# A change to a kernel

A Trainium2 kernel in Tile. Each change is traced through the code before it is run; then its result is given, and at the end why.

## The inputs

From the reference program:

~~~python
D_MODEL = 1024
BATCH = 1
SEQ = 512
DEPTH = 1
N_HEADS = 16
N_KV_HEADS = 2
GROUP = N_HEADS // N_KV_HEADS
HEAD_DIM = 64
WINDOW = 128
BLOCK = 128
ATTN_SCALE = 1.0 / math.sqrt(HEAD_DIM)
NEG_INF = -1e30
POOL_WINDOWS = (2, 4, 8, 16)
N_POOL_GROUPS = len(POOL_WINDOWS)
POOL_GROUP = 128
POOL_W = N_POOL_GROUPS * POOL_GROUP
Q_W = N_HEADS * HEAD_DIM
KV_W = N_KV_HEADS * HEAD_DIM
IN_W = Q_W + 2 * KV_W + POOL_W + 2 * D_MODEL
SPLITS = (Q_W, Q_W + KV_W, Q_W + 2 * KV_W, Q_W + 2 * KV_W + POOL_W, Q_W + 2 * KV_W + POOL_W + D_MODEL)
PEER_HEADS = 8
N_KEYS = 128
N_EXPERTS = N_KEYS * N_KEYS
D_KEY = 256
D_HALF = D_KEY // 2
PEER_TOPK = 16
PEER_CHUNK = 128
EPS = 1e-5
MIX_WIDTH = D_MODEL
ATTN_WIDTH = MIX_WIDTH // 2
ATTN_HEADS = ATTN_WIDTH // HEAD_DIM
SGU_WIDTH = MIX_WIDTH - ATTN_WIDTH
SGU_GROUP_DIM = 64
SGU_GROUPS = SGU_WIDTH // SGU_GROUP_DIM
SGU_CHUNK = 128
DILATED_PATTERNS = ((128, 1), (512, 4), (2048, 16))
BLOCK_Q = 128
ROPE_THETA = 500000.0
def setup_inputs(seed=0):
    out = dict(first_inputs(seed))
    for name, value in second_inputs(seed + 1).items():
        if name != "x":
            out[name + "_2"] = value
    return out
def setup_inputs(seed=0):
    import zlib
    import numpy as np
    out = dict(_drawn_inputs(seed))
    spreads = {}
    factors = {'attn_sinks': 5.386, 'sgu_ln_gain_2': 6.123, 'sgu_ln_bias_2': 33.727}
    for name, (base, spread) in spreads.items():
        noise = np.random.default_rng([zlib.crc32(name.encode()), seed]).standard_normal(out[name].shape)
        drawn = base * np.exp(spread * noise) if base else spread * noise
        out[name] = __import__('jax').numpy.asarray(drawn.astype(out[name].dtype))
    for name, factor in factors.items():
        out[name] = (out[name] * factor).astype(out[name].dtype)
    return out
~~~

## The kernel

This version passes the check below. Parts that the changes do not touch are left out, as marked.

~~~python
from contextlib import ExitStack
import numpy as np
import concourse.bass as bass
import concourse.tile as tile
from concourse import mybir
from concourse._compat import with_exitstack
F32 = mybir.dt.float32
F32R = mybir.dt.float32r
BF16 = mybir.dt.bfloat16
I32 = mybir.dt.int32
U32 = mybir.dt.uint32
AF = mybir.ActivationFunctionType
OP = mybir.AluOpType
AX = mybir.AxisListType
PSUM = bass.MemoryType.PSUM
S = 512
D = 1024
NT = S // 128
ND = D // 128
NEG = -1e30
NPARK = 68
NLEAD = 3
INV_FREQ = [1.0, 0.1939227432012558, 0.03760603070259094, 0.007292664609849453,
            0.0014142135623842478, 0.00027424818836152554, 5.3182957344688475e-05, 1.0313385246263351e-05]
TWO_PI = [6.28125, 0.0019378662109375, -2.562999725341797e-06, 3.968374517882012e-09]
PI_LO = 3.1415925
def row_bcast(ap, n):
    return bass.AP(tensor=ap.tensor, offset=ap.offset, ap=[[0, 128], [1, n]])
@with_exitstack
def body(ctx: ExitStack, tc: tile.TileContext, A: dict, out: bass.AP):
    nc = tc.nc
    V, SC, PE, GP, SY = nc.vector, nc.scalar, nc.tensor, nc.gpsimd, nc.sync
    const = ctx.enter_context(tc.tile_pool(name="const", bufs=1, reuse_waits="tile"))
    sm = ctx.enter_context(tc.tile_pool(name="sm", bufs=8, reuse_waits="tile"))
    ident = const.tile([128, 128], F32, name="ident")
    b_in = const.tile([128, 30], F32, name="b_in")
    pool_scale = const.tile([128, 4], F32, name="pool_scale")
    eps = const.tile([128, 2], F32, name="eps")
    V.memset(eps[:, 0:1], 1e-5)
    V.memset(eps[:, 1:2], 1e-6)
    def sqrt_ahead(after):
        w = sm.tile([128, 1], F32, name="warm", bufs=1)
        SC.activation(w, after, AF.Square)
        SC.activation(w, w, AF.Sqrt)
    sqrt_ahead(eps[:, 0:1])
    gn = ctx.enter_context(tc.tile_pool(name="gn", bufs=2, reuse_waits="tile"))
    def gain(name):
        g = gn.tile([128, D], F32, name="gain", tag="gain")
        SY.dma_start(g, row_bcast(A[name], D))
        return g
    def f(ap):
        return ap.bitcast(F32)
    def rstd_newton(var, which):
        w = sm.tile([128, 4], F32, name="nw")
        x, y, a, r = [w[:, k:k + 1] for k in range(4)]
        V.tensor_scalar(x, var, (1e-5, 1e-6)[which], None, op0=OP.add)
        V.tensor_scalar(a.bitcast(U32), x.bitcast(U32), 1, None, op0=OP.logical_shift_right)
        V.tensor_scalar(y.bitcast(U32), a.bitcast(U32), -1.0, 1597463007.0, op0=OP.mult, op1=OP.add)
        for c in (-3.0, -12.0, -768.0):
            V.scalar_tensor_tensor(a, x, y, y, op0=OP.mult, op1=OP.mult)
            V.scalar_tensor_tensor(y, a, c, y, op0=OP.add, op1=OP.mult)
        V.tensor_scalar(r, y, -1.0 / 8192.0, None, op0=OP.mult)
        return r
    def rstd_of(ss, n, which):
        sd = sm.tile([128, 1], F32, name="sd")
        SC.activation(sd, ss, AF.Sqrt, bias=eps[:, which:which + 1], scale=1.0 / n)
        r = sm.tile([128, 1], F32, name="rs")
        V.reciprocal(r, sd)
        return r
    def sumsq(junk_pool, x, n, scale=1.0):
        junk = junk_pool.tile([128, n], BF16, name="junk", tag="junk", bufs=1)
        ss = sm.tile([128, 1], F32, name="ss")
        SC.activation(junk, x, AF.Square, scale=scale, accum_out=ss)
        return ss
    def split_psum(ps, hi, lo, scale=None):
        if scale is None:
            SC.activation(hi, ps, AF.Copy)
            V.tensor_tensor(lo, ps, f(hi), op=OP.subtract)
        else:
            SC.activation(hi, ps, AF.Copy, scale=scale)
            V.scalar_tensor_tensor(lo, ps, scale, f(hi), op0=OP.mult, op1=OP.subtract)
    wps = []
    def wload(src, shape):
        pool = wps[-1]
        raw = pool.tile(shape, F32, name="wraw", tag="wraw", bufs=3)
        SY.dma_start(raw, src)
        hi = pool.tile(shape, F32R, name="whi", tag="whi")
        SC.activation(hi, raw, AF.Copy)
        lo = pool.tile(shape, F32R, name="wlo", tag="wlo")
        V.tensor_tensor(lo, raw, f(hi), op=OP.subtract)
        return hi, lo
    def mm3(ps, ah, al, bh, bl, start, stop):
        PE.matmul(ps, lhsT=ah, rhs=bh, start=start, stop=False)
        PE.matmul(ps, lhsT=ah, rhs=bl, start=False, stop=False)
        PE.matmul(ps, lhsT=al, rhs=bh, start=False, stop=stop)
    def to_feature(pst, xs_of, hi, lo, tiles=range(NT), nd=ND):
        for t in tiles:
            xs = xs_of(t)
            sl = slice(t * 128, (t + 1) * 128)
            for c in range(nd // 4):
                ps = pst.tile([128, 4, 128], F32, name="tr", tag="tr")
                for k in range(4):
                    d = 4 * c + k
                    PE.transpose(ps[:, k, :], xs[:, d * 128:(d + 1) * 128], ident)
                split_psum(ps, hi[:, 4 * c:4 * c + 4, sl], lo[:, 4 * c:4 * c + 4, sl])
    def fm_block(ps, wh, wl, xh, xl, nk):
        for k in range(nk):
            mm3(ps, wh[:, k, :], wl[:, k, :], xh[:, k, :], xl[:, k, :], k == 0, k == nk - 1)
    def halves(mm_pool, srcs, xh, xl, fill, parts=(0, 1)):
        ws = [wload(src, [128, ND, 128]) for src in srcs]
        pss = [mm_pool.tile([128, S], F32, name="mm", tag="mm") for _ in srcs]
        for part in parts:
            sl = slice(part * 256, part * 256 + 256)
            if part == parts[1]:
                fill()
            for (wh, wl), ps in zip(ws, pss):
                fm_block(ps[:, sl], wh, wl, xh[:, :, sl], xl[:, :, sl], ND)
        return pss
    def whole(x):
        return lambda k, sl: x[:, k, sl]
    def token_major(pools, wname, cols, nk, xh, xl, sink, lead=1, group=2, order=range(NT)):
        for n, c in enumerate(cols):
            pss = {t: p.tile([128, 512], F32, name="mm", tag="mm") for t, p in zip(order, pools)}
            kp0 = 0
            while kp0 < nk // 2:
                size = lead if n == 0 and kp0 == 0 else 1
                if kp0 + group >= nk // 2:
                    size = group
                kps = range(kp0, min(kp0 + size, nk // 2))
                ws = {kp: wload(A[wname][c, kp], [128, 2, 512]) for kp in kps}
                for t in order:
                    sl = slice(t * 128, (t + 1) * 128)
                    for kp in kps:
                        wh, wl = ws[kp]
                        for kk in range(2):
                            k = 2 * kp + kk
                            mm3(pss[t], xh(k, sl), xl(k, sl), wh[:, kk, :], wl[:, kk, :],
                                k == 0, k == nk - 1)
                    if kps[-1] == nk // 2 - 1:
                        sink(c, t, pss[t])
                kp0 = kps[-1] + 1
    with ExitStack() as st:
        wps.append(st.enter_context(tc.tile_pool(name="wpa", bufs=3, reuse_waits="tile")))
        ft = st.enter_context(tc.tile_pool(name="ft", bufs=2, reuse_waits="tile"))
        zq = st.enter_context(tc.tile_pool(name="zq", bufs=1, reuse_waits="tile"))
        sgp = st.enter_context(tc.tile_pool(name="sgp", bufs=1, reuse_waits="tile"))
        pmm = st.enter_context(tc.tile_pool(name="pmm", bufs=3, space=PSUM, reuse_waits="tile"))
        pst = st.enter_context(tc.tile_pool(name="pst", bufs=2, space=PSUM, reuse_waits="tile"))
        xh = ft.tile([128, ND, S], F32R, name="xh", tag="fh")
        xl = ft.tile([128, ND, S], F32R, name="xl", tag="fl")
        poh = zq.tile([128, 4, S], F32R, name="poh")
        pol = zq.tile([128, 4, S], F32R, name="pol")
        first = {}
        with ExitStack() as s1:
            wk = s1.enter_context(tc.tile_pool(name="wkn", bufs=2, reuse_waits="tile"))
            xts = []
            for t in range(NT):
                xt = wk.tile([128, D], F32, name="xt", bufs=4)
# ... lines 159 to 163 left out
            def xs_of(t):
                xt = xts[t]
                r = rstd_of(sumsq(wk, xt, D), D, 0)
                xs = wk.tile([128, D], F32, name="xs")
                V.scalar_tensor_tensor(xs, xt, r, g_mix, op0=OP.mult, op1=OP.mult)
                return xs
# ... lines 170 to 174 left out
        def zblock(blk):
            if blk in first:
                return first.pop(blk)
            wh, wl = wload(A["w_in"][blk], [128, ND, 128])
            ps = pmm.tile([128, S], F32, name="mm", tag="mm")
            fm_block(ps, wh, wl, xh, xl, ND)
            return ps
        with ExitStack() as s1:
            psc = s1.enter_context(tc.tile_pool(name="psc", bufs=1, space=PSUM, reuse_waits="tile"))
            zp = s1.enter_context(tc.tile_pool(name="zp", bufs=1, reuse_waits="tile"))
            mask = zp.tile([128, 256], F32, name="mask")
            SY.dma_start(mask, A["mask_swa"])
            sink = zp.tile([128, 16], F32, name="sink")
            SY.dma_start(sink, row_bcast(A["attn_sinks"], 16))
            recip = zp.tile([128, 4, 16], F32, name="recip")
            SY.dma_start(recip, A["pool_recip"])
            qT = zp.tile([128, 8, S], F32, name="qT")
            kT = zp.tile([128, S], F32, name="kT")
            vT = zp.tile([128, S], F32, name="vT")
            vtok = zp.tile([128, NT, 128], F32, name="vtok")
# ... lines 195 to 201 left out
            tps = pst.tile([128, 4, 128], F32, name="tr", tag="tr")
# ... lines 203 to 205 left out
            with ExitStack() as s2:
                wk = s2.enter_context(tc.tile_pool(name="wkp", bufs=2, reuse_waits="tile"))
                wgr = wk.tile([128, 4, 128], F32, name="wgr", bufs=1)
                SY.dma_start(wgr, A["w_pool_grp"])
                wgh = wk.tile([128, 4, 128], F32R, name="wgh", bufs=1)
                wgl = wk.tile([128, 4, 128], F32R, name="wgl", bufs=1)
                split_psum(wgr, wgh, wgl)
                for j in range(4):
                    ps = zblock(10 + j)
                    p = wk.tile([128, 16 + S], F32, name="pz")
# ... lines 216 to 218 left out
                    for lv in range(j + 1):
                        nx = wk.tile([128, 16 + S], F32, name="pw")
# ... lines 221 to 223 left out
                    ad = wk.tile([128, S], F32, name="pad", bufs=1)
# ... lines 225 to 227 left out
                    ah = wk.tile([128, S], F32R, name="pah", bufs=1)
                    al = wk.tile([128, S], F32R, name="pal", bufs=1)
                    split_psum(ad, ah, al)
                    ps = psc.tile([128, S], F32, name="sc", tag="sc", bufs=2)
                    mm3(ps, wgh[:, j, :], wgl[:, j, :], ah, al, True, True)
                    split_psum(ps, poh[:, j, :], pol[:, j, :], pool_scale[:, j:j + 1])
            att = s1.enter_context(tc.tile_pool(name="att", bufs=2, reuse_waits="tile"))
            oh = ft.tile([128, ND, S], F32R, name="oh", tag="fh")
            ol = ft.tile([128, ND, S], F32R, name="ol", tag="fl")
            for i in range(NT):
                nk = 1 if i == 0 else 2
                k0 = (i + 1 - nk) * 128
                o = att.tile([128, D], F32, name="otok", bufs=1)
                for g in range(2):
                    sl = slice(64 * g, 64 * g + 64)
                    mx = sm.tile([128, 8], F32, name="mx")
                    sb = att.tile([128, 8, 256], F32, name="sb")
                    for h in range(8):
                        if h % 2 == 0:
                            sp2 = psc.tile([128, 2, 256], F32, name="sc", tag="sc", bufs=2)
# ... lines 248 to 254 left out
                    m = sm.tile([128, 8], F32, name="m")
                    V.tensor_tensor(m, mx, sk, op=OP.max)
                    es = sm.tile([128, 8], F32, name="es")
                    V.tensor_tensor(es, sk, m, op=OP.subtract)
                    SC.activation(es, es, AF.Exp)
                    nm = sm.tile([128, 8], F32, name="nm")
                    V.tensor_scalar(nm, m, -1.0, None, op0=OP.mult)
                    sums = sm.tile([128, 8], F32, name="sums")
# ... lines 263 to 267 left out
                    po = psc.tile([128, 8, 64], F32, name="pv", tag="pv")
                    for hp in range(4):
                        tp = pst.tile([128, 4, 128], F32, name="tr", tag="tr")
                        pt = att.tile([128, 4, 128], F32, name="pt")
# ... lines 272 to 288 left out
                for c in range(2):
                    tp = pst.tile([128, 4, 128], F32, name="tr", tag="tr")
# ... lines 291 to 295 left out
            for c in range(8):
                for w in range(2):
                    blk = 14 + 8 * w + c
                    ps = zblock(blk)
                    s_ = sgp.tile([128, S], F32, name=f"sg{w}{c}")
                    SC.activation(s_, ps, AF.Sigmoid, bias=b_in[:, blk:blk + 1])
                    gates.append(s_)
        resid = ctx.enter_context(tc.tile_pool(name="resid", bufs=1, side="right", reuse_waits="tile"))
        hres = resid.tile([128, NT, D], F32, name="hres")
        for t in range(NT):
            SY.dma_start(hres[:, t, :], A["x"][t * 128:(t + 1) * 128, :])
        with ExitStack() as s1:
            pmx = s1.enter_context(tc.tile_pool(name="pmx", bufs=2, space=PSUM, reuse_waits="tile"))
            mh = ft.tile([128, ND, S], F32R, name="mh", tag="fh")
            ml = ft.tile([128, ND, S], F32R, name="ml", tag="fl")
            for c in range(8):
                sg = gates[2 * c:2 * c + 2]
                wh, wl = wload(A["w_attn_up"][c], [128, ND, 128])
                ps = pmm.tile([128, S], F32, name="mm", tag="mm")
# ... lines 315 to 317 left out
                ps = pmm.tile([128, S], F32, name="mm", tag="mm")
# ... lines 319 to 322 left out
            def to_h(c, t, ps):
                sl = slice(c * 512, (c + 1) * 512)
                V.tensor_tensor(hres[:, t, sl], hres[:, t, sl], ps, op=OP.add)
            sqrt_ahead(sg[0][:, 0:1])
            token_major([pmm] * 3 + [pmx], "w_o", range(2), ND, whole(mh), whole(ml), to_h)
    with ExitStack() as st:
        wp = st.enter_context(tc.tile_pool(name="wpb", bufs=4, reuse_waits="tile"))
        wps.append(wp)
        keep = st.enter_context(tc.tile_pool(name="keep", bufs=1, reuse_waits="tile"))
        dram = st.enter_context(tc.tile_pool(name="dram", bufs=1, space=bass.MemoryType.DRAM))
        hp = st.enter_context(tc.tile_pool(name="hp", bufs=4, reuse_waits="tile"))
        gt = st.enter_context(tc.tile_pool(name="gt", bufs=4, reuse_waits="tile"))
        psh = st.enter_context(tc.tile_pool(name="psh", bufs=2, space=PSUM, reuse_waits="tile"))
        TD = S - 128
        TG = 16
        NG = TD // TG
        wdr = dram.tile([NG, 128, 128, TG], F32, name="wdr")
        park = dram.tile([max(NPARK, 1), 128, TD], F32, name="park")
        gff = gain("g_ffn")
        io = keep.tile([128, 128], F32, name="io")
        SY.dma_start(io, row_bcast(A["iota"], 128))
        xtok = keep.tile([128, D], F32, name="xtok")
        ix = keep.tile([128, 128], I32, name="ix")
        gw0 = keep.tile([128, 128], F32, name="gw0")
        xh = keep.tile([128, ND, S], F32R, name="x2h")
        xl = keep.tile([128, ND, S], F32R, name="x2l")
        mix = ExitStack()
        pmm = mix.enter_context(tc.tile_pool(name="pmm2", bufs=2, space=PSUM, reuse_waits="tile"))
        with ExitStack() as s1:
            wk = s1.enter_context(tc.tile_pool(name="wk2", bufs=2, reuse_waits="tile"))
            pst = s1.enter_context(tc.tile_pool(name="pst2", bufs=2, space=PSUM, reuse_waits="tile"))
            def xs_of(t):
                xt = hres[:, t, :]
                r = rstd_of(sumsq(wk, xt, D), D, 0)
                xs = xtok if t == 0 else wk.tile([128, D], F32, name="xs")
                V.scalar_tensor_tensor(xs, xt, r, gff, op0=OP.mult, op1=OP.mult)
                return xs
            to_feature(pst, xs_of, xh, xl, (0, 1))
            first = halves(pmm, [A["w_query"][0], A["w_query"][1]], xh, xl,
                           lambda: to_feature(pst, xs_of, xh, xl, (2, 3)))
        def h_block(n):
            uh, ul = wload(A["u_cols"][n], [128, ND, 128])
            ps = psh.tile([128, TD], F32, name="hps", tag="hps")
            fm_block(ps, uh, ul, xh[:, :, 128:], xl[:, :, 128:], ND)
            hg = hp.tile([128, TD], F32, name="hg", tag="hg")
            SC.activation(hg, ps, AF.Gelu)
            return hg
        def park_blocks():
            for n in range(NPARK):
                SY.dma_start(park[n], h_block(NLEAD + n))
                yield
        def gather_steps():
            a = keep.tile([128, 128], F32, name="ga")
            for h in range(8):
                hs = slice(16 * h, 16 * h + 16)
                for s_ in range(16 * h, 16 * h + 16):
                    u = gt.tile([128, D], F32, name="gu", tag="gu")
                    GP.indirect_dma_start(out=u, out_offset=None, in_=A["u_experts"],
                                          in_offset=bass.IndirectOffsetOnAxis(ap=ix[:, s_:s_ + 1], axis=0))
                    V.tensor_tensor_reduce(out=u, in0=u, in1=xtok, scale=1.0, scalar=0.0,
                                           op0=OP.mult, op1=OP.add, accum_out=a[:, s_:s_ + 1])
                    yield
                SC.activation(a[:, hs], a[:, hs], AF.Gelu)
                V.tensor_tensor(a[:, hs], a[:, hs], gw0[:, hs], op=OP.mult)
                for s_ in range(16 * h, 16 * h + 16):
                    v = gt.tile([128, D], F32, name="gv", tag="gu")
                    GP.indirect_dma_start(out=v, out_offset=None, in_=A["v_experts"],
                                          in_offset=bass.IndirectOffsetOnAxis(ap=ix[:, s_:s_ + 1], axis=0))
                    V.scalar_tensor_tensor(hres[:, 0, :], v, a[:, s_:s_ + 1], hres[:, 0, :],
                                           op0=OP.mult, op1=OP.add)
                    yield
        parks = park_blocks()
        gathers = gather_steps()
        def spread(gen, n):
            for _ in range(n):
                next(gen, None)
        with mix as s1:
            rt = s1.enter_context(tc.tile_pool(name="rt", bufs=1, reuse_waits="tile"))
            psc = s1.enter_context(tc.tile_pool(name="psc2", bufs=2, space=PSUM, reuse_waits="tile"))
            psw = s1.enter_context(tc.tile_pool(name="psw", bufs=2, space=PSUM, reuse_waits="tile"))
            sv = rt.tile([128, NT, 16, 16], F32, name="sv")
            si = rt.tile([128, NT, 16, 16], U32, name="si")
            def top16(vals, idx, src, work):
                V.max(vals[:, 0:8], src)
                V.max_index(idx[:, 0:8], vals[:, 0:8], src)
                V.match_replace(work, vals[:, 0:8], src, -3.0e38)
                V.max(vals[:, 8:16], work)
                V.max_index(idx[:, 8:16], vals[:, 8:16], work)
            for hp_ in range(16):
                if hp_ < len(first):
                    ps = first[hp_]
                else:
                    wh, wl = wload(A["w_query"][hp_], [128, ND, 128])
                    ps = pmm.tile([128, S], F32, name="mm", tag="mm")
                    fm_block(ps, wh, wl, xh, xl, ND)
                q2 = rt.tile([128, S], F32, name="q2", bufs=2)
                SC.activation(q2, ps, AF.Copy)
                sk = rt.tile([128, 128], F32, name="sk", bufs=2)
                SY.dma_start(sk, A["sub_keys"][hp_])
                ps = psc.tile([128, NT, 128], F32, name="sc", tag="sc")
                for t in range(NT):
                    PE.matmul(ps[:, t, :], lhsT=q2[:, t * 128:(t + 1) * 128], rhs=sk)
                sc = rt.tile([128, NT, 128], F32, name="rsc", bufs=3)
                SC.activation(sc, ps, AF.Copy)
                if hp_ % 2:
                    spread(parks, 1)
                for t in range(NT):
                    tmp = rt.tile([128, 128], F32, name="rtmp", bufs=2)
                    top16(sv[:, t, hp_, :], si[:, t, hp_, :], sc[:, t, :], tmp)
            for t in range(NT):
                sif = rt.tile([128, 16, 16], BF16, name="sif", bufs=2)
                V.tensor_copy(sif, si[:, t])
                fv = rt.tile([128, 8, 16], F32, name="fv", bufs=2)
                fi = rt.tile([128, 8, 16], U32, name="fi", bufs=2)
                sp_ = sv[:, t].rearrange("p (h w) a -> p h w a", w=2)
                cand = rt.tile([128, 8, 112], F32, name="cand", bufs=2)
                V.tensor_tensor(cand[:, :, 0:64].rearrange("p h (a b) -> p h a b", b=16),
                                sp_[:, :, 0, 0:4, None].to_broadcast([128, 8, 4, 16]),
                                sp_[:, :, 1, None, :].to_broadcast([128, 8, 4, 16]), op=OP.add)
                V.tensor_tensor(cand[:, :, 64:112].rearrange("p h (a b) -> p h a b", b=4),
                                sp_[:, :, 0, 4:16, None].to_broadcast([128, 8, 12, 4]),
                                sp_[:, :, 1, None, 0:4].to_broadcast([128, 8, 12, 4]), op=OP.add)
                for h in range(8):
                    if h % 2:
                        spread(parks, 1)
                    ctmp = rt.tile([128, 112], F32, name="ctmp", bufs=2)
                    top16(fv[:, h, :], fi[:, h, :], cand[:, h, :], ctmp)
                fif = fi.rearrange("p h s -> p (h s)")
                over = rt.tile([128, 128], U32, name="over")
                V.tensor_scalar(over, fif, 64.0, -64.0, op0=OP.max, op1=OP.add)
                V.tensor_scalar(over, over, 2, None, op0=OP.logical_shift_right)
                V.scalar_tensor_tensor(fif, over, 12.0, fif, op0=OP.mult, op1=OP.add)
                sel = []
                for w in range(2):
                    spread(parks, 1)
                    ab = rt.tile([128, 128], U32, name=f"ab{w}")
                    if w == 0:
                        V.tensor_scalar(ab, fif, 4, None, op0=OP.logical_shift_right)
                    else:
                        V.tensor_scalar(ab, fif, 15, None, op0=OP.bitwise_and)
                    abf = rt.tile([128, 128], F32, name=f"abf{w}")
                    V.tensor_copy(abf, ab)
                    eq = rt.tile([128, 8, 16, 16], BF16, name="eq", bufs=2)
                    eqf = eq.rearrange("p h s a -> p (h s) a")
                    V.tensor_tensor(eqf, abf[:, :, None].to_broadcast([128, 128, 16]),
                                    io[:, None, 0:16].to_broadcast([128, 128, 16]), op=OP.is_equal)
                    src = sif.rearrange("p (h w) a -> p h w a", w=2)[:, :, w, None, :].to_broadcast([128, 8, 16, 16])
                    V.tensor_tensor(eq, eq, src, op=OP.mult)
                    for half in (8, 4, 2):
                        V.tensor_tensor(eqf[:, :, 0:half], eqf[:, :, 0:half], eqf[:, :, half:2 * half], op=OP.add)
                    sl_ = rt.tile([128, 128], F32, name=f"sel{w}")
                    V.tensor_tensor(sl_, eqf[:, :, 0], eqf[:, :, 1], op=OP.add)
                    sel.append(sl_)
                gw = gw0 if t == 0 else rt.tile([128, 128], F32, name="gw")
                g3 = gw.rearrange("p (h s) -> p h s", h=8)
                V.tensor_tensor(g3, fv, fv[:, :, 0:1].to_broadcast([128, 8, 16]), op=OP.subtract)
                SC.activation(gw, gw, AF.Exp)
                gs = sm.tile([128, 8], F32, name="gs")
                V.tensor_reduce(gs, g3, axis=AX.X, op=OP.add)
                V.reciprocal(gs, gs)
                V.tensor_tensor(g3, g3, gs[:, :, None].to_broadcast([128, 8, 16]), op=OP.mult)
                if t == 0:
                    ixf = rt.tile([128, 128], F32, name="ixf")
                    V.scalar_tensor_tensor(ixf, sel[0], 128.0, sel[1], op0=OP.mult, op1=OP.add)
                    V.tensor_copy(ix, ixf)
                    continue
                tp = psw.tile([128, 4, 128], F32, name="wps", tag="wps")
                for k, y in enumerate((sel[0], sel[1], gw)):
                    PE.transpose(tp[:, k, :], y, ident)
                sT = rt.tile([128, 3, 128], F32, name="sT", bufs=2)
                SC.activation(sT, tp[:, 0:3, :], AF.Copy)
                nT = rt.tile([128, 3, 128], F32, name="nT", bufs=2)
                SC.activation(nT, tp[:, 0:3, :], AF.Copy, scale=-1.0)
                for q in range(128 // TG):
                    stg = rt.tile([128, 128, TG], F32, name="stg", bufs=2)
                    for c in range(TG // 8):
                        t8 = q * TG + 8 * c
                        oj = rt.tile([128, 8, 128], F32, name="oj", bufs=2)
                        V.tensor_tensor(oj, io[:, None, :].to_broadcast([128, 8, 128]),
                                        sT[:, 1, t8:t8 + 8, None].to_broadcast([128, 8, 128]), op=OP.is_equal)
                        for e in range(2):
                            ps = psw.tile([128, 4, 128], F32, name="wps", tag="wps")
                            for k in range(4):
                                tok = t8 + 4 * e + k
                                og = rt.tile([128, 128], F32, name="og", bufs=4)
                                if k % 2 == 0:
                                    V.tensor_scalar(og, io, sT[:, 0, tok:tok + 1], sT[:, 2, tok:tok + 1],
                                                    op0=OP.is_equal, op1=OP.mult)
                                else:
                                    SC.activation(og, io, AF.Abs, bias=nT[:, 0, tok:tok + 1])
                                    SC.activation(og, og, AF.Relu, scale=nT[:, 2, tok:tok + 1],
                                                  bias=sT[:, 2, tok:tok + 1])
                                PE.matmul(ps[:, k, :], lhsT=oj[:, 4 * e + k, :], rhs=og)
                            o = 8 * c + 4 * e
                            SC.activation(stg[:, :, o:o + 4].rearrange("p i t -> p t i"), ps, AF.Copy)
                    SY.dma_start(wdr[(t - 1) * (128 // TG) + q], stg)
                    spread(parks, 2 - q % 2)
                    spread(gathers, 1 if t == 1 else 2)
        dn = st.enter_context(tc.tile_pool(name="dn", bufs=2, reuse_waits="tile"))
        wd = st.enter_context(tc.tile_pool(name="wd", bufs=3, reuse_waits="tile"))
        psa = st.enter_context(tc.tile_pool(name="psa", bufs=1, space=PSUM, reuse_waits="tile"))
        acc = [[psa.tile([128, 512], F32, name=f"acc{t}{c}") for c in range(2)] for t in range(3)]
        def parked(n):
            return NLEAD <= n < NLEAD + NPARK
        raws, spl, hgs, hws, wts = {}, {}, {}, {}, {}
        def dload(kind, n):
            if n >= 128:
                return
            if kind == "u":
                if parked(n):
                    hg = hp.tile([128, TD], F32, name="hg", tag="hg")
                    SY.dma_start(hg, park[n - NLEAD])
                    hgs[n] = hg
                    return
                pool, src = wp, A["u_cols"][n].rearrange("p k j -> p (k j)")
            else:
                pool, src = wd, A["v_experts"][n * 128:(n + 1) * 128, :]
            raw = pool.tile([128, D], F32, name="wraw", tag="wraw", bufs=3)
            SY.dma_start(raw, src)
            raws[kind, n] = raw
        def dsplit(kind, n):
            if n >= 128 or (kind == "u" and parked(n)):
                return
            pool = wp if kind == "u" else wd
            raw = raws.pop((kind, n))
            hi = pool.tile([128, D], F32R, name="whi", tag="whi")
            SC.activation(hi, raw, AF.Copy)
            lo = pool.tile([128, D], F32R, name="wlo", tag="wlo")
            V.tensor_tensor(lo, raw, f(hi), op=OP.subtract)
            spl[kind, n] = hi, lo
        def wtile(g):
            if g < 16:
                wt = dn.tile([128, NG, 8, TG], F32, name="wt")
                SY.dma_start(wt, wdr[:, :, 8 * g:8 * g + 8, :].rearrange("g j i t -> j g i t"))
                wts[g] = wt
        def h_stage(n):
            if n >= 128:
                return
            if not parked(n):
                uh, ul = [y.rearrange("p (k j) -> p k j", k=ND) for y in spl.pop(("u", n))]
                ps = psh.tile([128, TD], F32, name="hps", tag="hps")
                fm_block(ps, uh, ul, xh[:, :, 128:], xl[:, :, 128:], ND)
                hg = hp.tile([128, TD], F32, name="hg", tag="hg")
                SC.activation(hg, ps, AF.Gelu)
            else:
                hg = hgs.pop(n)
            hw = dn.tile([128, TD], F32, name="hw")
            V.tensor_tensor(hw.rearrange("p (g t) -> p g t", g=NG), hg.rearrange("p (g t) -> p g t", g=NG),
                            wts[n // 8][:, :, n % 8, :], op=OP.mult)
            hh = dn.tile([128, TD], F32R, name="hh", bufs=4)
            hl = dn.tile([128, TD], F32R, name="hl", bufs=4)
# ... lines 574 to 576 left out
        def v_stage(n):
            hh, hl = hws.pop(n)
            vh, vl = spl.pop(("v", n))
            if n >= 125:
                tail[n] = hh, hl, vh, vl
            for t in range(3 if n < 125 else 0):
                sl = slice(t * 128, (t + 1) * 128)
                for c in range(2):
                    cs = slice(c * 512, (c + 1) * 512)
                    mm3(acc[t][c], hh[:, sl], hl[:, sl], vh[:, cs], vl[:, cs], n == 0, n == 127)
        with tc.manual_schedule():
            for m in range(NLEAD):
# ... lines 589 to 628 left out
    with ExitStack() as st:
        wps.append(st.enter_context(tc.tile_pool(name="wpc", bufs=4, reuse_waits="tile")))
        def xs_norm(wk, t, g):
            xt = hres[:, t, :]
            r = rstd_of(sumsq(wk, xt, D), D, 1)
            xs = wk.tile([128, D], F32, name="xs")
            V.scalar_tensor_tensor(xs, xt, r, g, op0=OP.mult, op1=OP.mult)
            return xs
        with ExitStack() as s2:
            ft = s2.enter_context(tc.tile_pool(name="ft3", bufs=1, side="right", reuse_waits="tile"))
            tk = s2.enter_context(tc.tile_pool(name="tk3", bufs=1, side="right", reuse_waits="tile"))
            wk = s2.enter_context(tc.tile_pool(name="wk3", bufs=2, side="right", reuse_waits="tile"))
            pmm = s2.enter_context(tc.tile_pool(name="pmm3", bufs=4, space=PSUM, reuse_waits="tile"))
            pst = s2.enter_context(tc.tile_pool(name="pst3", bufs=2, space=PSUM, reuse_waits="tile"))
            psc = s2.enter_context(tc.tile_pool(name="psc3", bufs=1, space=PSUM, reuse_waits="tile"))
            mask = tk.tile([128, 512], F32, name="mask_d")
            SY.dma_start(mask, A["mask_dil"])
            wsT = tk.tile([128, 8, 128], F32, name="wsT")
# ... lines 647 to 649 left out
            bsp = tk.tile([128, 8], F32, name="bsp")
            SY.dma_start(bsp, A["b_sp"])
            pos_i = tk.tile([128, NT], I32, name="pos_i")
            SY.dma_start(pos_i, A["positions"])
            pos = tk.tile([128, NT], F32, name="pos")
            V.tensor_copy(pos, pos_i)
            ang = tk.tile([128, NT, 8], F32, name="ang")
            for j in range(8):
                V.tensor_scalar(ang[:, :, j], pos, INV_FREQ[j], None, op0=OP.mult)
            kk = tk.tile([128, NT, 8], F32, name="kk")
# ... lines 660 to 665 left out
            sin = tk.tile([128, NT, 1, 8], F32, name="sin")
            cos = tk.tile([128, NT, 1, 8], F32, name="cos")
            SC.activation(sin[:, :, 0, :], ang, AF.Sin)
            an = tk.tile([128, NT, 8], F32, name="an")
# ... lines 670 to 673 left out
            xh = ft.tile([128, ND, S], F32R, name="x3h", tag="xh")
            xl = ft.tile([128, ND, S], F32R, name="x3l", tag="xl")
            with tc.tile_pool(name="wkx", bufs=2, reuse_waits="tile") as wkx:
                gfin = gain("ln_final_g")
                gpre = gain("g_pre2")
                def xs_final(t):
                    xt = hres[:, t, :]
                    r = rstd_of(sumsq(wkx, xt, D), D, 0)
                    V.scalar_tensor_tensor(xt, xt, r, gfin, op0=OP.mult, op1=OP.mult)
                    return xs_norm(wkx, t, gpre)
                to_feature(pst, xs_final, xh, xl)
            gln = gain("g_ln2")
            qk_T = [tk.tile([128, 4, S], F32, name=f"qkT{w}", tag=f"qkT{w}") for w in range(2)]
            va = tk.tile([128, NT, 512], F32, name="va")
            gu = tk.tile([128, NT, 512], F32, name="gu")
            gv = tk.tile([128, NT, 512], F32, name="gv")
            s3 = s2.enter_context(ExitStack())
            att = s3.enter_context(tc.tile_pool(name="att3", bufs=2, reuse_waits="tile"))
            def proj(c, t, ps):
                if c < 2:
                    q = wk.tile([128, 8, 64], F32, name="qtok", tag="qtok")
# ... lines 695 to 699 left out
                    r1 = wk.tile([128, 8, 8], F32, name="r1", bufs=1)
                    r2 = wk.tile([128, 8, 8], F32, name="r2", bufs=1)
                    r3 = wk.tile([128, 8, 8], F32, name="r3", bufs=1)
                    r4 = wk.tile([128, 8, 8], F32, name="r4", bufs=1)
# ... lines 704 to 709 left out
                    tp = pst.tile([128, 4, 128], F32, name="tr", tag="tr")
# ... lines 711 to 720 left out
                else:
                    y = gv[:, t, :]
                    SC.activation(y, ps, AF.Gelu)
                    st_ = sm.tile([128, 6], F32, name="bst")
                    V.bn_stats(st_, y)
                    ag = sm.tile([128, 2], F32, name="bag")
# ... lines 727 to 732 left out
            ch = [ft.tile([128, 4, S], F32R, name="ca")]
            cl = [ft.tile([128, 4, S], F32R, name="cb")]
            gcat = gain("g_cat2")
            def half_feature(y, t, k0):
                xs = wk.tile([128, 512], F32, name="xs2", tag="qtok")
                if k0 == 0:
                    r = rstd_newton(sumsq(wk, y, 512, 512 ** -0.5), 1)
                else:
                    r = rstd_of(sumsq(wk, y, 512), 512, 1)
                V.scalar_tensor_tensor(xs, y, r, gcat[:, k0 * 128:k0 * 128 + 512], op0=OP.mult, op1=OP.mult)
                ps = pst.tile([128, 4, 128], F32, name="tr", tag="tr")
                for k in range(4):
                    PE.transpose(ps[:, k, :], xs[:, k * 128:(k + 1) * 128], ident)
                sl = slice(t * 128, (t + 1) * 128)
                split_psum(ps, ch[k0 // 4][:, :, sl], cl[k0 // 4][:, :, sl])
            def scores(t):
                N = (t + 1) * 128
                sb = att.tile([128, 8, 512 if t % 2 else 384], F32, name="sb", tag=f"sb{t % 2}", bufs=1)
                mx = sm.tile([128, 8], F32, name="mx")
                for h in range(8):
                    sl = slice(64 * (h % 2), 64 * (h % 2) + 64)
                    sp = psc.tile([128, 512], F32, name="sc", tag="sc")
                    PE.matmul(sp[:, :N], lhsT=qk_T[0][sl, h // 2, t * 128:(t + 1) * 128], rhs=qk_T[1][sl, h // 2, :N])
                    V.tensor_tensor_reduce(out=sb[:, h, :N], in0=sp[:, :N], in1=mask[:, 512 - N:], scale=1.0,
                                           scalar=-3.0e38, op0=OP.add, op1=OP.max, accum_out=mx[:, h:h + 1])
                nm = sm.tile([128, 8], F32, name="nm")
                V.tensor_scalar(nm, mx, -1.0, None, op0=OP.mult)
                sums = sm.tile([128, 8], F32, name="sums")
# ... lines 761 to 763 left out
                V.reciprocal(sums, sums)
                return sb, sums
            def values(t, sb, sums):
                nk = t + 1
                o = att.tile([128, 512], F32, name="otok", bufs=1)
                po = psc.tile([128, 8, 64], F32, name="pv", tag="pv")
                for h in range(8):
                    tp = pst.tile([128, 4, 128], F32, name="tr", tag="tr")
                    for k in range(nk):
                        PE.transpose(tp[:, k, :], sb[:, h, k * 128:(k + 1) * 128], ident)
                    pt = att.tile([128, 4, 128], F32, name="pt")
                    if h % 2:
                        SC.activation(pt[:, :nk, :], tp[:, :nk, :], AF.Copy)
                    else:
                        V.tensor_copy(pt[:, :nk, :], tp[:, :nk, :])
                    for k in range(nk):
                        PE.matmul(po[:, h, :], lhsT=pt[:, k, :], rhs=va[:, k, h * 64:(h + 1) * 64],
                                  start=(k == 0), stop=(k == nk - 1))
                V.tensor_tensor(o.rearrange("p (h d) -> p h d", h=8), po,
                                sums[:, :, None].to_broadcast([128, 8, 64]), op=OP.mult)
                half_feature(o, t, 0)
            def spatial():
                for g in range(8):
                    ps = psc.tile([128, NT, 64], F32, name="sc", tag="sc")
                    sl = slice(64 * g, 64 * g + 64)
                    PE.matmul(ps, lhsT=wsT[:, g, :], rhs=gv[:, :, sl])
                    SC.activation(gv[:, :, sl], ps, AF.Identity, bias=bsp[:, g:g + 1])
            got = {3: scores(3)}
            token_major([pmm] * 4, "w_in_2", (2,), ND, whole(xh), whole(xl), proj)
            got[2] = scores(2)
            values(3, *got[3])
            token_major([pmm] * 4, "w_in_2", (4,), ND, whole(xh), whole(xl), proj)
            got[1] = scores(1)
            values(2, *got[2])
# ... lines 798 to 801 left out
            ch.append(tk.tile([128, 4, S], F32R, name="cc", tag="qkT0"))
            cl.append(tk.tile([128, 4, S], F32R, name="cd", tag="qkT1"))
            token_major([pmm] * 4, "w_in_2", (3,), ND, whole(xh), whole(xl), proj)
            s3.close()
            gpm = gain("post_mix")
            gpf = gain("g_pf2")
            yt = ft.tile([128, NT, D], F32, name="yt", tag="xh")
            x4 = st.enter_context(tc.tile_pool(name="x4", bufs=1, reuse_waits="tile"))
            x4h = x4.tile([128, ND, S], F32R, name="x4h", tag="x4h")
            x4l = x4.tile([128, ND, S], F32R, name="x4l")
            def to_y(c, t, ps):
                SC.activation(yt[:, t, c * 512:(c + 1) * 512], ps, AF.Copy)
                if c == 1:
                    r = rstd_of(sumsq(wk, yt[:, t, :], D), D, 1)
                    V.scalar_tensor_tensor(yt[:, t, :], yt[:, t, :], r, gpm, op0=OP.mult, op1=OP.mult)
                    V.tensor_tensor(hres[:, t, :], hres[:, t, :], yt[:, t, :], op=OP.add)
                    r = rstd_of(sumsq(wk, hres[:, t, :], D), D, 1)
                    V.scalar_tensor_tensor(yt[:, t, :], hres[:, t, :], r, gpf, op0=OP.mult, op1=OP.mult)
                    if t > 1:
                        to_feature(pst, lambda t: yt[:, t, :], x4h, x4l, (t,))
            token_major([pmm] * 4, "w_out_2", range(2), ND, lambda k, sl: ch[k // 4][:, k % 4, sl], lambda k, sl: cl[k // 4][:, k % 4, sl], to_y, order=(3, 2, 1, 0))
            pss = halves(pmm, [A[w][c] for c in range(2) for w in ("w_gate", "w_up")], x4h, x4l,
                         lambda: to_feature(pst, lambda t: yt[:, t, :], x4h, x4l, (1, 0)), (1, 0))
            sg01 = gn.tile([128, 2, S], F32, name="sg01", tag="gain")
            for c in range(2):
                SC.activation(sg01[:, c, :], pss[2 * c], AF.Silu)
                V.tensor_tensor(sg01[:, c, :], sg01[:, c, :], pss[2 * c + 1], op=OP.mult)
        with ExitStack() as s2:
            wk = s2.enter_context(tc.tile_pool(name="wk4", bufs=2, reuse_waits="tile"))
            ft = s2.enter_context(tc.tile_pool(name="ft4", bufs=1, reuse_waits="tile"))
            pmm = s2.enter_context(tc.tile_pool(name="pmm4", bufs=8, space=PSUM, reuse_waits="tile"))
            def fblock(w, c):
                wh, wl = wload(A[w][c], [128, ND, 128])
                ps = pmm.tile([128, S], F32, name="mm", tag="mm")
                fm_block(ps, wh, wl, x4h, x4l, ND)
                return ps
            gpf = gain("post_ffn")
            fh = ft.tile([128, 22, S], F32R, name="fh")
            fl = ft.tile([128, 22, S], F32R, name="fl")
            for c in range(22):
                if c < 2:
                    sg = sg01[:, c, :]
                else:
                    ps = fblock("w_gate", c)
                    sg = wk.tile([128, S], F32, name="sg")
# ... lines 847 to 850 left out
            yf = x4.tile([128, NT, D], F32, name="yf", tag="x4h")
            def to_f(c, t, ps):
                SC.activation(yf[:, t, c * 512:(c + 1) * 512], ps, AF.Copy)
                if c == 1:
                    r = rstd_of(sumsq(wk, yf[:, t, :], D), D, 1)
                    V.scalar_tensor_tensor(yf[:, t, :], yf[:, t, :], r, gpf, op0=OP.mult, op1=OP.mult)
                    V.tensor_tensor(yf[:, t, :], yf[:, t, :], hres[:, t, :], op=OP.add)
                    SY.dma_start(out[t * 128:(t + 1) * 128, :], yf[:, t, :])
            token_major([pmm] * 4, "w_down", range(2), 22, whole(fh), whole(fl), to_f)
def _cols(w):
    k, n = w.shape
    return np.ascontiguousarray(w.reshape(k // 128, 128, n // 128, 128).transpose(2, 1, 0, 3))
def _rows(w):
    k, n = w.shape
    return np.ascontiguousarray(w.reshape(k // 256, 2, 128, n // 512, 512).transpose(3, 0, 2, 1, 4))
def _part(v):
    return np.ascontiguousarray(v.reshape(-1, 128).T)
def prepare(I):
    I = {k: np.asarray(v) for k, v in I.items()}
    A = {}
# ... lines 871 to 915 left out
def kernel(**inputs):
# ... lines 917 to 920 left out
    for name, a in prepare(inputs).items():
        arrays[f"in_{name}_dram"] = a
        aps[name] = nc.dram_tensor(f"in_{name}_dram", a.shape, mybir.dt.from_np(a.dtype), kind="ExternalInput").ap()
    out = nc.dram_tensor("out_0_dram", (S, D), F32, kind="ExternalOutput").ap()
# ... lines 925 to 929 left out
~~~

## The check

Each version is built for the chip and then run in the instruction-level simulator with its race detector on. The run must end, and the outputs must be finite and agree with the reference within bounds. A version can fail by a data race, a semaphore race, a deadlock, NaN or inf, wrong values, a read of memory that it has not written, or a refusal by the build. The simulator fills memory that was never written with NaN and refuses most reads of bytes that still belong to an earlier tile. Tile gives a tile its slot at its first write; tiles of one tag take their slots in the order in which the code first writes them, while other ready work may be reordered; a deadlock over slots is found when the kernel is built. The race detector takes semaphore waits and drains, with what follows from them, as order. Queue order serves between TensorE's matmuls and transposes, except in the row-tile case below; on another engine it does not order a compute instruction's write after an earlier compute instruction's read, whatever the distance. It also counts as data races, when nothing orders them, two engines on one PSUM bank and 32-partition quadrant, reads included; two matmuls from different row tiles of one tiling mode into one bank and quadrant; and two Pool instructions in which different Q7 cores both read or both write the same 16 partitions, the cores being counted from each operand's start partition. A wait on an engine's compute instruction covers its earlier compute instructions. Most reads of SBUF or PSUM bytes last written under another tensor's name are refused, padding included.

## Change 1, to the kernel above

~~~diff
--- before.py
+++ after.py
@@ -20,6 +20,9 @@
 NEG = -1e30
 NPARK = 68
 NLEAD = 3
+GATH = (0, 1, 2, 2)
+PARKS = ((), (2, 2), (2, 2), (2, 2))
+OGV = ((), (0, 2), (0, 2), (0, 2))
 INV_FREQ = [1.0, 0.1939227432012558, 0.03760603070259094, 0.007292664609849453,
             0.0014142135623842478, 0.00027424818836152554, 5.3182957344688475e-05, 1.0313385246263351e-05]
 TWO_PI = [6.28125, 0.0019378662109375, -2.562999725341797e-06, 3.968374517882012e-09]
@@ -402,6 +405,8 @@
             psw = s1.enter_context(tc.tile_pool(name="psw", bufs=2, space=PSUM, reuse_waits="tile"))
             sv = rt.tile([128, NT, 16, 16], F32, name="sv")
             si = rt.tile([128, NT, 16, 16], U32, name="si")
+            fv = rt.tile([128, NT, 8, 16], F32, name="fv")
+            fi = rt.tile([128, NT, 8, 16], U32, name="fi")
             def top16(vals, idx, src, work):
                 V.max(vals[:, 0:8], src)
                 V.max_index(idx[:, 0:8], vals[:, 0:8], src)
@@ -429,25 +434,23 @@
                 for t in range(NT):
                     tmp = rt.tile([128, 128], F32, name="rtmp", bufs=2)
                     top16(sv[:, t, hp_, :], si[:, t, hp_, :], sc[:, t, :], tmp)
-            for t in range(NT):
+                if hp_ % 2 == 0:
+                    continue
+                h = hp_ // 2
+                cand = rt.tile([128, NT, 112], F32, name="cand", bufs=2)
+                V.tensor_tensor(cand[:, :, 0:64].rearrange("p t (a b) -> p t a b", b=16),
+                                sv[:, :, hp_ - 1, 0:4, None].to_broadcast([128, NT, 4, 16]),
+                                sv[:, :, hp_, None, :].to_broadcast([128, NT, 4, 16]), op=OP.add)
+                V.tensor_tensor(cand[:, :, 64:112].rearrange("p t (a b) -> p t a b", b=4),
+                                sv[:, :, hp_ - 1, 4:16, None].to_broadcast([128, NT, 12, 4]),
+                                sv[:, :, hp_, None, 0:4].to_broadcast([128, NT, 12, 4]), op=OP.add)
+                for t in range(NT):
+                    ctmp = rt.tile([128, 112], F32, name="ctmp", bufs=2)
+                    top16(fv[:, t, h, :], fi[:, t, h, :], cand[:, t, :], ctmp)
+            def decode(t):
                 sif = rt.tile([128, 16, 16], BF16, name="sif", bufs=2)
                 V.tensor_copy(sif, si[:, t])
-                fv = rt.tile([128, 8, 16], F32, name="fv", bufs=2)
-                fi = rt.tile([128, 8, 16], U32, name="fi", bufs=2)
-                sp_ = sv[:, t].rearrange("p (h w) a -> p h w a", w=2)
-                cand = rt.tile([128, 8, 112], F32, name="cand", bufs=2)
-                V.tensor_tensor(cand[:, :, 0:64].rearrange("p h (a b) -> p h a b", b=16),
-                                sp_[:, :, 0, 0:4, None].to_broadcast([128, 8, 4, 16]),
-                                sp_[:, :, 1, None, :].to_broadcast([128, 8, 4, 16]), op=OP.add)
-                V.tensor_tensor(cand[:, :, 64:112].rearrange("p h (a b) -> p h a b", b=4),
-                                sp_[:, :, 0, 4:16, None].to_broadcast([128, 8, 12, 4]),
-                                sp_[:, :, 1, None, 0:4].to_broadcast([128, 8, 12, 4]), op=OP.add)
-                for h in range(8):
-                    if h % 2:
-                        spread(parks, 1)
-                    ctmp = rt.tile([128, 112], F32, name="ctmp", bufs=2)
-                    top16(fv[:, h, :], fi[:, h, :], cand[:, h, :], ctmp)
-                fif = fi.rearrange("p h s -> p (h s)")
+                fif = fi[:, t].rearrange("p h s -> p (h s)")
                 over = rt.tile([128, 128], U32, name="over")
                 V.tensor_scalar(over, fif, 64.0, -64.0, op0=OP.max, op1=OP.add)
                 V.tensor_scalar(over, over, 2, None, op0=OP.logical_shift_right)
@@ -475,7 +478,7 @@
                     sel.append(sl_)
                 gw = gw0 if t == 0 else rt.tile([128, 128], F32, name="gw")
                 g3 = gw.rearrange("p (h s) -> p h s", h=8)
-                V.tensor_tensor(g3, fv, fv[:, :, 0:1].to_broadcast([128, 8, 16]), op=OP.subtract)
+                V.tensor_tensor(g3, fv[:, t], fv[:, t, :, 0:1].to_broadcast([128, 8, 16]), op=OP.subtract)
                 SC.activation(gw, gw, AF.Exp)
                 gs = sm.tile([128, 8], F32, name="gs")
                 V.tensor_reduce(gs, g3, axis=AX.X, op=OP.add)
@@ -485,7 +488,7 @@
                     ixf = rt.tile([128, 128], F32, name="ixf")
                     V.scalar_tensor_tensor(ixf, sel[0], 128.0, sel[1], op0=OP.mult, op1=OP.add)
                     V.tensor_copy(ix, ixf)
-                    continue
+                    return None
                 tp = psw.tile([128, 4, 128], F32, name="wps", tag="wps")
                 for k, y in enumerate((sel[0], sel[1], gw)):
                     PE.transpose(tp[:, k, :], y, ident)
@@ -493,6 +496,8 @@
                 SC.activation(sT, tp[:, 0:3, :], AF.Copy)
                 nT = rt.tile([128, 3, 128], F32, name="nT", bufs=2)
                 SC.activation(nT, tp[:, 0:3, :], AF.Copy, scale=-1.0)
+                return sT, nT
+            def gate_matrix(t, sT, nT):
                 for q in range(128 // TG):
                     stg = rt.tile([128, 128, TG], F32, name="stg", bufs=2)
                     for c in range(TG // 8):
@@ -505,7 +510,7 @@
                             for k in range(4):
                                 tok = t8 + 4 * e + k
                                 og = rt.tile([128, 128], F32, name="og", bufs=4)
-                                if k % 2 == 0:
+                                if k in OGV[t]:
                                     V.tensor_scalar(og, io, sT[:, 0, tok:tok + 1], sT[:, 2, tok:tok + 1],
                                                     op0=OP.is_equal, op1=OP.mult)
                                 else:
@@ -516,8 +521,15 @@
                             o = 8 * c + 4 * e
                             SC.activation(stg[:, :, o:o + 4].rearrange("p i t -> p t i"), ps, AF.Copy)
                     SY.dma_start(wdr[(t - 1) * (128 // TG) + q], stg)
-                    spread(parks, 2 - q % 2)
-                    spread(gathers, 1 if t == 1 else 2)
+                    spread(parks, PARKS[t][q % 2])
+                    spread(gathers, GATH[t])
+            decode(0)
+            ahead = {1: decode(1)}
+            for t in range(1, NT):
+                if t + 1 < NT:
+                    ahead[t + 1] = decode(t + 1)
+                gate_matrix(t, *ahead.pop(t))
+            spread(parks, NPARK)
         dn = st.enter_context(tc.tile_pool(name="dn", bufs=2, reuse_waits="tile"))
         wd = st.enter_context(tc.tile_pool(name="wd", bufs=3, reuse_waits="tile"))
         psa = st.enter_context(tc.tile_pool(name="psa", bufs=1, space=PSUM, reuse_waits="tile"))
@@ -819,7 +831,7 @@
                     V.scalar_tensor_tensor(yt[:, t, :], hres[:, t, :], r, gpf, op0=OP.mult, op1=OP.mult)
                     if t > 1:
                         to_feature(pst, lambda t: yt[:, t, :], x4h, x4l, (t,))
-            token_major([pmm] * 4, "w_out_2", range(2), ND, lambda k, sl: ch[k // 4][:, k % 4, sl], lambda k, sl: cl[k // 4][:, k % 4, sl], to_y, order=(3, 2, 1, 0))
+            token_major([pmm] * 4, "w_out_2", range(2), ND, lambda k, sl: ch[k // 4][:, k % 4, sl], lambda k, sl: cl[k // 4][:, k % 4, sl], to_y, group=3, order=(3, 2, 1, 0))
             pss = halves(pmm, [A[w][c] for c in range(2) for w in ("w_gate", "w_up")], x4h, x4l,
                          lambda: to_feature(pst, lambda t: yt[:, t, :], x4h, x4l, (1, 0)), (1, 0))
             sg01 = gn.tile([128, 2, S], F32, name="sg01", tag="gain")
~~~

### Trace

1. The diff, hunk by hunk.
 - Constants: `GATH`, `PARKS`, `OGV`, all indexed by t.
 - `fv`, `fi` become single `rt` tiles `[128, NT, 8, 16]`, allocated beside `sv`, `si`.
 - Inside the `hp_` loop, odd trips now build `cand` `[128, NT, 112]` and run `top16` for head `hp_ // 2` over the four token tiles. The old per-t loop becomes `decode(t)`, which loses its cand, `top16` and four `spread(parks, 1)` calls.
 - The `g3` subtraction reads `fv[:, t]`.
 - `continue` becomes `return None`.
 - `decode` returns `sT, nT`; `gate_matrix(t, sT, nT)` takes the rest.
 - The `og` choice uses `OGV[t]`.
 - The spread counts use `PARKS` and `GATH`; a driver runs `decode` one tile ahead and drains `parks`.
 - `w_out_2` gets `group=3`.

2. Are the new `cand` operands correctly shaped? `cand[:, :, 0:64]` rearranged with b=16 gives `[128, 4, 4, 16]`. `sv[:, :, hp_ - 1, 0:4, None]` is `[128, 4, 4, 1]`, broadcast to the same shape, and `sv[:, :, hp_, None, :]` is `[128, 4, 1, 16]`. The second part covers 64:112, which is 48 = 12 x 4: `[128, 4, 12, 1]` against `[128, 4, 1, 4]`. Each has a partition dim and three free dims, as before with 8 heads in place of 4 tiles. All are SBUF, start at partition 0, and run on VectorE. The shapes agree.

3. Is the pairing of halves the same? The old code used `"p (h w) a -> p h w a"` with w=2, so w=0 is row 2h and w=1 is row 2h+1. For hp_=1: h=0, rows 0 and 1. For hp_=7: h=3, rows 6 and 7. For hp_=15: h=7, rows 14 and 15. Row `hp_ - 1` was written in the previous trip, row `hp_` in this trip by `top16(sv[:, t, hp_, :], ...)` above the `continue`, all four t. Both precede the read in code, and Tile tracks the read-after-write on `sv`. The values match the old ones.

4. Are all of `fv` and `fi` written before `decode` reads them? Odd hp_ from 1 to 15 gives h = 0..7, and the inner loop gives t = 0..3; `V.max` writes elements 0:8 and 8:16 of `fv[:, t, h, :]`, and `max_index` the same of `fi`. That is every element of both tiles, under the same names. `decode(0)` comes after the loop. No unwritten byte is read.

5. Does the in-place fix of `fif` still touch only its own tile? `fi[:, t].rearrange("p h s -> p (h s)")` is a contiguous run of 128 in row t. An index 64+4m+r becomes over = m (4m+r shifted right by 2), plus 12m gives 64+16m+r, so a = 4+m, b = r, which is the layout of the 64:112 part. Each t is decoded once, so the correction is applied once.

6. Space in `rt`. `fv`: 2 x 512 = 1024 bytes before, 2048 now; `fi` the same, so +2048 together. `cand`: 2 x 3584 = 7168 before, 2 x 1792 = 3584 now, so -3584. The net is 1536 bytes less; no other tile changes size. PSUM pools are unchanged: pmm2 2, psc2 2, psw 2, psh 2, eight banks.

7. Does running `decode` ahead overrun `sT` and `nT`, both `bufs=2`? Code order is decode 0, decode 1, decode 2, gate 1, decode 3, gate 2, gate 3. `sT` of tile 1 takes slot 0 and tile 2 slot 1. Tile 3 wants slot 0, whose last reader is in gate 1, already earlier in code. At most two are live, and nothing that frees slot 0 depends on tile 3. No cycle arises there.

8. The single-buffer tiles: `over`, `ab0`, `ab1`, `abf0`, `abf1`, `sel0`, `sel1`, `gw`, `ixf`. Could one be read by `gate_matrix` after the next `decode` has replaced it? `gate_matrix` reads only `io`, `sT`, `nT` and its own `oj`, `og`, `stg`, `ps`. The last readers of `sel0`, `sel1`, `gw` are the three `PE.transpose` calls inside `decode`. The `wps` tile of `decode` is read by the `sT` and `nT` activations, also inside.

9. Which waits went with the removed block? It held only VectorE work and park calls; no explicit wait or semaphore. The data edges are made by Tile from the new accesses. Same-engine read-after-write (`top16` output into `tensor_tensor`) needs a semaphore by the Trainium skill's DRAIN warning; these are ordinary tile accesses, and Tile generates the semaphores.

10. Park count. Odd hp_: 8. `decode`: two per call, four calls, 8. `gate_matrix`: 8 q x 2 x 3 tiles = 48. Sum 64; then `spread(parks, NPARK)` takes the last 4 and `next(gen, None)` absorbs the rest. All 68 are written. Before: 8 + 16 + 8 + 36 = 68. Could the later stage read an unwritten `park[n]`? All writes are traced inside the `mix` block, before `dload` is called. `h_block` uses `wp`, `hp`, `psh`, which outlive `mix`, and late-bound `xh` is still `x2h` there.

11. Gathers: `GATH[t]` gives 8 + 16 + 16 = 40, equal to the old `1 if t == 1 else 2`. The first is in gate 1, after `decode(0)` wrote `ix` and `gw0`. Lines that consume the rest are left out, but the generator arrives there in the same position. `PARKS[t][q % 2]` with t in 1..3 never meets the empty tuple, and `OGV` (0, 2) equals `k % 2 == 0`.

12. `group=3` with nk=8, so nk//2=4. n=0: kp0=0, size 1 (0+3 is not >= 4); kp0=1, 1+3>=4, size 3, kps 1, 2, 3. n=1: the same. Each kp appears once, start at k=0, stop at k=7, and the sink fires when kps ends at 3. Do three live pairs fit? `wpc` has `bufs=4` for whi and wlo; `wraw` has 3 and frees after its split. n=0 takes slots 0 and 1, 2, 3; n=1 kp 0 takes slot 0, free after its matmuls.

13. Can the n=1 group wait on itself? Its three loads need slots 1 to 3, held by n=0's last group, whose matmuls and `to_y` copies are all earlier in code. n=1's `pss` for t=3 reuses the bank freed by the c=0 copy. The `to_feature` transposes in `to_y` use pst, different banks. The four `halves` loads that follow need, for their `whi` and `wlo` slots, only finished matmuls. The chain always moves backwards in code.

14. New closures: `decode` and `gate_matrix` assign `tp`, `ps`, `o`, `sel`, `gw` locally and use `fv`, `fi`, `si`, `rt`, `psw` from the enclosing body, all bound before the call. No name is read before its assignment.

15. Weighing: the riskiest new access is the lookahead use of `sT`/`nT` across `decode(t + 1)`, closed by `bufs=2` and the order `decode(t + 1)` then `gate_matrix(t, *ahead.pop(t))`. Next is the three-kp group, which fits four slots. No fault emerged in space, shapes, counts or order. The forecast is that the version passes.

Verdict before the run: it passes the check (chance of passing: 90 in 100).

### Result

The version passed the check.

## Why change 1 passed

A near version produced NaN or inf:

~~~text
NonfiniteError: park_2805 has 49152 nan elements, 100%
~~~

From that version to this one:

~~~diff
--- before.py
+++ after.py
@@ -22,4 +22,5 @@
 NLEAD = 3
 GATH = (0, 1, 2, 2)
+PARKS = ((), (2, 2), (2, 2), (2, 2))
 OGV = ((), (0, 2), (0, 2), (0, 2))
 INV_FREQ = [1.0, 0.1939227432012558, 0.03760603070259094, 0.007292664609849453,
@@ -521,5 +522,5 @@
                             SC.activation(stg[:, :, o:o + 4].rearrange("p i t -> p t i"), ps, AF.Copy)
                     SY.dma_start(wdr[(t - 1) * (128 // TG) + q], stg)
-                    spread(parks, 2 - q % 2)
+                    spread(parks, PARKS[t][q % 2])
                     spread(gathers, GATH[t])
             decode(0)
@@ -529,4 +530,5 @@
                     ahead[t + 1] = decode(t + 1)
                 gate_matrix(t, *ahead.pop(t))
+            spread(parks, NPARK)
         dn = st.enter_context(tc.tile_pool(name="dn", bufs=2, reuse_waits="tile"))
         wd = st.enter_context(tc.tile_pool(name="wd", bufs=3, reuse_waits="tile"))
~~~

The place most likely to break was the count of parked blocks. `next(gen, None)` gives no error when too few steps are asked for, yet `parked(n)` makes the later stage load all 68 blocks from `park`. Removing the old `if h % 2: spread(parks, 1)` took away 4 x 4 = 16 steps.

This version restores them. The `hp_` loop gives 8, `decode` 2 x 4 = 8, and `PARKS` (2, 2) over 8 trips of q and three tiles gives 48. That is 64, and `spread(parks, NPARK)` writes the last four while `park`'s producers are still in scope.

The near version kept `spread(parks, 2 - q % 2)`: 12 per tile, 36 in all, so 52 of 68 blocks. Sixteen were never written. Its message counts 49152 = 128 x 384 elements, 100% NaN, which is exactly one `park[n]` block. The read is likely `SY.dma_start(hg, park[n - NLEAD])`; the message names `park` but no instruction.

`PARKS` alone would leave four blocks unwritten (not run); the final drain alone would cover 52 + 16 (not run).

The deciding rule comes from the code, `NPARK` steps traced before the loads, and from the check, whose simulator fills unwritten memory with NaN.

On a chip. No chip run of this version is shown, and a pass in the simulator leaves that open.

The trace in hindsight. The forecast was right. Step 10 decided it: 8 + 8 + 48 = 64, then four more, against 8 + 16 + 8 + 36 = 68 before; both sums recount correctly.

Step 8 is false in "`gate_matrix` reads only `io`, `sT`, `nT`": its `spread` calls also advance the generators, which read `ix`, `gw0`, `xtok`, `hres` and `xh`, `xl`. It is also false in "The last readers of `sel0`, `sel1`, `gw` are the three `PE.transpose` calls": at t = 0 `sel` is last read by the `ixf` operation. Neither touches the single-buffer conclusion.

Step 11 leaves the remaining gathers to left-out lines. The pass settles, for the checker, the lookahead in steps 7 and 8 and the three-block weight group in steps 12 and 13.

To carry over. When a change removes or moves calls that advance a generator with `next(gen, None)`, recount every remaining step against the number of blocks the later stage reads, because a shortfall raises no error where it arises.
